# A change to a kernel

A Trainium2 kernel in raw Bass. Each change is traced through the code before it is run; then its result is given, and at the end why.

## The inputs

From the reference program:

~~~python
D_MODEL = 1024
BATCH = 1
SEQ = 256
DEPTH = 1
DEC_BATCH = 1
DEC_SEQ = 1024
PAST_LEN = 128
D_RNN = D_MODEL // 2
N_RNN_HEADS = 8
RNN_HEAD_DIM = D_RNN // N_RNN_HEADS
CONV_RNN_WIDTH = 4
LRU_C = 8.0
D_CONV = D_MODEL // 2
CONV_WIDTH = 31
D_IN = 2 * D_RNN + 2 * D_CONV
N_MEM = 256
N_XHEADS = 4
XHEAD_DIM = D_MODEL // N_XHEADS
N_PEER_HEADS = 8
N_KEYS = 128
N_EXPERTS = N_KEYS * N_KEYS
PEER_TOPK = 16
D_QUERY = 256
D_SUBKEY = D_QUERY // 2
PEER_BLOCK = 128
EPS = 1e-6
kernel_name = "hybrid_rglru_conformer_peer_encoder"
~~~

The reference program's inputs, by name, type and shape:

~~~text
x_prompt: float32 [1, 256, 1024]
x_sample: float32 [1, 1024, 1024]
mem_prompt: float32 [1, 256, 1024]
mem_sample: float32 [1, 256, 1024]
g_mix: float32 [1, 1024]
w_in: float32 [1, 1024, 2048]
conv4_w: float32 [1, 4, 512]
conv4_b: float32 [1, 512]
lru_wa: float32 [1, 2, 8, 64, 64]
lru_ba: float32 [1, 2, 8, 64]
lru_wx: float32 [1, 2, 8, 64, 64]
lru_bx: float32 [1, 2, 8, 64]
lru_lam: float32 [1, 2, 512]
conv31_w: float32 [1, 31, 512]
conv31_b: float32 [1, 512]
conv_ln_g: float32 [1, 512]
conv_ln_b: float32 [1, 512]
g_out_rnn: float32 [1, 512]
g_out_conv: float32 [1, 512]
w_out: float32 [1, 1024, 1024]
g_xattn: float32 [1, 1024]
g_mem: float32 [1, 1024]
w_xq: float32 [1, 1024, 1024]
w_xkv: float32 [1, 1024, 2048]
w_xo: float32 [1, 1024, 1024]
g_peer: float32 [1, 1024]
w_pq: float32 [1, 1024, 2048]
peer_sub_keys: float32 [1, 8, 2, 128, 128]
peer_u: float32 [1, 16384, 1024]
peer_v: float32 [1, 16384, 1024]
g_final: float32 [1024]
~~~

## The kernel

This version passes the check below. Parts that the changes do not touch are left out, as marked.

~~~python
import concourse.bass as bass
from concourse import mybir
from contextlib import ExitStack
P = 128
D = 1024
KD = D // P
SEQ = (256, 1024)
T = sum(SEQ)
NB = T // P
NBG = (SEQ[0] // P, SEQ[1] // P)
NMEM = 256
MB = NMEM // P
# ... lines 13 to 18 left out
PICKS = PH * TOPK
# ... lines 20 to 29 left out
for _n, _w in COLS:
    COL[_n] = NCOL
# ... lines 32 to 59 left out
RU, RU_ALL = 5, 7
RV = 8
VG = RV // 4
ZN = 4
ZW = 64
TURN = 6
TURNS = PICKS / TURN
GROUP = 4
TT = PICKS // GROUP
Q = 4
QP = PICKS // Q
ND = 2
NG = NB - ND
# ... lines 73 to 87 left out
def paced(n):
    lo = (1.5, 11.3)[n]
    at = lambda turn: lo + 0.57 * (turn - 3)
    return {name: tuple(at(x) for x in turn) if isinstance(turn, tuple) else at(turn) for name, turn in STEADY.items()}
PACED = [paced(0), paced(1)]
def places():
    whole, done, out = sum(LENGTH[kind] for kind, _ in STEPS), 0, []
    for kind, i in STEPS:
        at = done / whole * sum(WINDOW_LENGTH.values())
        for w in sorted(WINDOW_LENGTH):
            if at < WINDOW_LENGTH[w]:
                out.append((w, at / WINDOW_LENGTH[w] * TURNS, kind, i))
                break
            at -= WINDOW_LENGTH[w]
        done += LENGTH[kind]
    return out
PLACES = places()
def steps_in(w):
    return [(turn, kind, i) for window, turn, kind, i in PLACES if window == w]
WIDE_U = 3 * PICKS
LENT_FROM, LENT_TO = PICKS + 4, PICKS + 72
def u_ring(n):
    own = list(range(RU))
    if n < LENT_FROM:
        return own
    if n < 2 * PICKS:
# ... lines 114 to 122 stand in the diff
    return slots[:n + 1].count(slots[n])
RNN_AT = 6
ACTS0_AT, ROUTE1_AT, PLACE_AT = 14, 8, 8
Z_GROUPS = 13
DOTS_FROM, DOTS_TO = 6, 180
DOTS = dict(first=66, center=67, scale=70, glue=71, roots=74, mix=94, norm1=98, h1=100, top=104, probs=105,
            add=110, norm2=111, h2=113, q=(118, 120, 124, 126))
TAPS = dict(center=2, scale=10, glue=14, roots=22, mix=74, norm1=88, h1=92, top=104, probs=107, add=122, norm2=125,
            h2=129, q=(139, 139, 144, 144))
MEANS1, VARIANCES1, SUMS1 = 5, 9, 14
NEAR, FAR = 4 * P, SEQ[1]
SLICES = [(0, 0, 256), (1, 0, 128), (1, 128, 128), (1, 256, 128), (1, 384, 128), (1, 512, 256), (1, 768, 256)]
def taker(job):
    return "dve" if job[:2] == ("z", "a") else "act"
def taken(m, n, engine):
    return len(m.tiles) * sum(taker(j) == engine for j in JOBS[:n + 1])
def z_groups(n):
    return 0 if n <= ACTS0_AT else Z_GROUPS * (n - ACTS0_AT) // (len(JOBS) - ACTS0_AT)
def beside(dots):
    return max(Z_GROUPS, dots // GROUP - 1)
def b_groups(n):
    if n < SUMS1:
        return beside(DOTS["first" if n < MEANS1 else "center" if n < VARIANCES1 else "scale"])
    lo, hi = beside(DOTS["roots"]), beside(DOTS["mix"])
    return lo + (hi - lo) * (n - SUMS1) // (len(B_JOBS) - 1 - SUMS1)
# ... lines 148 to 154 stand in the diff
        self.rows = [(self.first + i) * P for i in range(self.nb)] + [T + (2 * g + i) * P for i in range(MB)]
        self.tiles = [(lo, min(BANK, self.T - lo)) for lo in range(0, self.T, BANK)]
        for_group = lambda name: sem(f"{name}_{g}")
        self.std_ready, self.rstd_ready, self.xn_ready = (for_group(n) for n in ("std_ready", "rstd_ready", "xn_ready"))
        self.tr_done, self.ht_ready, self.tile_done = (for_group(n) for n in ("tr_done", "ht_ready", "tile_done"))
        self.act_took, self.dve_took = for_group("act_took"), for_group("dve_took")
        self.pads_ready, self.gm_load, self.wo_load = (for_group(n) for n in ("pads_ready", "gm_load", "wo_load"))
        self.b_done, self.b_took, self.b_store = for_group("b_done"), for_group("b_took"), [sem(f"b_store{i}") for i in range(5 * g)]
        self.out_done, self.out_took = for_group("out_done"), for_group("out_took")
        self.feed, self.slot = FEED[g], FED_SLOT[g]
        self.x_again = [[sem(f"x_again{i}{h}_{g}") for h in range(2)] for i in range(2 * g)]
        self.x1_store = [[sem(f"x1_store{i}{h}_{g}") for h in range(2)] for i in range(2 * g)]
class Again:
    def __init__(self, sem, past):
        self.sem, self.past = sem, past
    def at(self, n):
        return self.past + n
class Attention:
    def __init__(self, xc, ac, bc, turned, scored, logits):
        self.XC, self.AC, self.BC, self.turned, self.scored, self.logits = xc, ac, bc, turned, scored, logits
def build(nc, a):
# ... lines 176 to 183 left out
    h_d = nc.dram_tensor("h_scratch", (NG, P, D), f32).ap()
    ht_d = nc.dram_tensor("ht_scratch", (ND, P, KD, P), f32).ap()
    ctx = ExitStack()
    with ctx:
# ... lines 188 to 197 left out
        IDX = [sb(f"IDX{i}", PICKS, u32)[:, :] for i in range(2)]
# ... lines 199 to 201 left out
        ACTS, ACTT = sb("ACTS", PICKS)[:, :], sb("ACTT", P)[:, :]
# ... lines 203 to 207 left out
        UR, VR = 0, RU * D
        H_AT = VR + RV * D
        SET_AT = H_AT + 2 * D
        QK_AT = SET_AT + 3 * D
        VO_AT = QK_AT + KD * D
# ... lines 213 to 218 left out
        u_slot = [cut(UR + r * D, D) for r in range(RU)]
        v_slot = [cut(VR + r * D, D) for r in range(RV)]
        H = [cut(H_AT + i * D, D) for i in range(2)]
# ... lines 222 to 226 left out
        u_slot += H
        UT = [cut(QK_AT + i * D, D) for i in range(4)]
        VT = [cut(QK_AT + (4 + i) * D, D) for i in range(4)]
        HT = cut(VO_AT, ND * D)
        ht = HT.rearrange("p (k t) -> p k t", k=KD)
# ... lines 232 to 238 left out
        XC, AC, BC = (cut(SET_AT + i * D, D) for i in range(3))
        HS = [cut(VO_AT + 6 * D, D), XC]
        first = Attention(XC, AC, BC, bank(4, 2), bank(6, 2), bank(4, 2))
        side = Attention(*(cut(VR + i * D, D) for i in (4, 5, 6)), bank(0, 2), bank(2, 2), bank(0, 2))
        later = Attention(XC, AC, BC, bank(6, 2), bank(6, 2), bank(6, 2))
# ... lines 244 to 249 left out
        def h_at(b):
            return H[0] if b == 0 else HS[b % 2] if b >= DENSE_FROM else bank(2 if b % 2 else 4, 2)
        SV, SIF = XC[:, 0:256], XC[:, 256:512]
        CV, I0, I1, E0 = (XC[:, 512 + i * 128:640 + i * 128] for i in range(4))
# ... lines 254 to 270 left out
        m0.WO = u_slot[:RU] + [H[0], cut(VR + 7 * D, D), take(D)]
# ... lines 272 to 274 left out
        m0.HT = take(KD * SEQ[0]).rearrange("p (k t) -> p k t", k=KD)
# ... lines 276 to 285 left out
        m0.xtile = lambda b, half: (XC if b == 0 else side.XC)[:, half * BANK:(half + 1) * BANK]
# ... lines 287 to 294 left out
        E2 = take(D)
# ... lines 296 to 299 left out
        m1.HT = QK.rearrange("p (k t) -> p k t", k=KD)
        m1.KV = cut(QK_AT, KD * NMEM)
        m1.MT = [t.rearrange("p (k t) -> p k t", k=4) for t in (E2, XS0)]
        m1.TH, m1.TQ, m1.TX, m1.TB = XC, AC, BC, XS1
        m1.WO = [m1.AF, m1.AB, m1.A2, m1.XR[0], m1.XR[1], H[1], E2, XS1]
        m1.RING = [cut(VO_AT + i * D, 2 * D) for i in (0, 2)]
        m1.xs = [m1.AF, m1.AB, m1.A2]
        m1.junk = m1.XR[0]
        subk = [XS1, m1.TS]
        QPT = [m1.XR[1][:, i * BANK:(i + 1) * BANK] for i in range(2)]
        w_stage = [cut(VO_AT + i * D, D) for i in (4, 5, 6)]
        w_bank = lambda n: bank(4 + n % 2)
        m1.SQ = [m1.AF, m1.AB, m1.A2, m1.TQ]
        m1.zbank = lambda n, t: bank(4 + (2 * n + t) % 4)
        m1.turn_bank = lambda i: bank(6, 2)
        m1.b_bank = lambda n: bank(6 + n % 2)
        m1.rnn_col = bank(5)[:, 320:328]
        m1.out_bank = lambda b, half: bank(6 + half)
        m1.xtile = lambda b, half: (XC if b == 0 else XS0 if b % 2 else H[0])[:, half * BANK:(half + 1) * BANK]
        stage = [BC[:, 0:BANK], BC[:, BANK:], AC[:, BANK:], XS0[:, 0:BANK], XS0[:, BANK:]]
        lent = m1.WO[0:4]
        def index_bank(b):
            return bank((4, 1, 7)[min(b, 2)])[:, 0:P]
# ... lines 323 to 329 stand in the diff
            return b if b < NG - 1 else NB - 1 if b == NG - 1 else b - 1
        def g_final(b):
            return BC
        groups = (m0, m1)
        def xp4(i):
            g, lo, n = SLICES[i]
            m = groups[g]
            return cut(m.xp_at, CH * m.pitch).rearrange("p (c w) -> p c w", c=CH)[:, :, lo:lo + n]
        def ts4(i):
            g, lo, n = SLICES[i]
            return (AC if i == 1 else groups[g].TS)[:, 0:CH * n].rearrange("p (c w) -> p c w", c=CH)
        def deviations(i):
            return groups[SLICES[i][0]].TH2[:, 0:SLICES[i][2]]
        def stat_bank(i, n):
            return bank((0, 4)[i] + n if i < 2 else 2 + n)
        def conv_col(i):
            return stat_bank(i, 1)[:, 300:300 + SLICES[i][2] // P]
        def conv_rr(i):
            g, lo, n = SLICES[i]
            at = NB + groups[g].first + lo // P
# ... lines 350 to 366 left out
        IDX += [ones512[:, :].bitcast(u32), col("conv31_w", 0, P).bitcast(u32)]
        IDXT += [cut(SPARE + i * P, P).bitcast(u32) for i in range(2)] + [OI[1][:, 0:P].bitcast(u32)]
        GAT += [cut(SPARE + (2 + i) * P, P) for i in range(2)] + [OI[0][:, 0:P]]
        IDX = [IDX[i] for i in (0, 1, 0, 1, 0, 2, 1, 3)]
# ... lines 371 to 403 left out
        u_load = [sem(f"u_load{r}") for r in range(RU_ALL)]
        v_load = [sem(f"v_load{r}") for r in range(VG)]
        dot_ready, gelu_ready, a_ready, a_turned, at_ready = (sem(n) for n in
            ("dot_ready", "gelu_ready", "a_ready", "a_turned", "at_ready"))
        z_zero, z_ready, v_used = sem("z_zero"), sem("z_ready"), sem("v_used")
        x2t_load, gf_load, y_added, ss3, y_ready2, y_store = (sem(n) for n in
            ("x2t_load", "gf_load", "y_added", "ss3", "y_ready2", "y_store"))
# ... lines 411 to 425 left out
        def _(sp):
            sp.dma_start(cols[:, :], a["cols"]).then_inc(s_cols, 16)
            def load_x(m, i):
# ... lines 429 to 431 left out
                sp.dma_start(m.xs[i % n], a["xm"][m.rows[i]:m.rows[i] + P, :]).then_inc(m.x_load[i % n], 16)
            def wait_item(m, kind, i):
# ... lines 434 to 436 left out
                elif kind == "w":
                    sp.wait_ge(w_done, 4 * (i + 1))
                elif kind == "pq":
# ... lines 440 to 443 left out
            def load_item(m, j):
                s = m.slot[j]
                held = former(m.slot, j)
# ... lines 447 to 460 left out
            def load_again(m, b):
                for half in range(2):
                    if m.g == 1 and b >= 3:
                        sp.wait_ge(m.x1_store[b % 2][half], 16 * stored(b - 2))
                    src = a["xm"][m.rows[b]:m.rows[b] + P, half * BANK:(half + 1) * BANK]
                    sp.dma_start(m.xtile(b, half), src).then_inc(m.x_again[b % 2 * m.g][half], 16)
            def stored(b):
                return (b + 1) // 2
            def store_x1(b):
                for half in range(2):
                    sp.wait_ge(m1.out_took, 4 * b + 3 + half)
                    dst = x1_d[m1.rows[b]:m1.rows[b] + P, half * BANK:(half + 1) * BANK]
                    sp.dma_start(dst, m1.xtile(b, half)).then_inc(m1.x1_store[b % 2][half], 16)
            def flat(x):
                return x.rearrange("p k n -> p (k n)")
            def load_x1(b):
                sp.wait_ge(idxt_ready, b)
                for half in range(2):
                    sp.wait_ge(m1.x1_store[b % 2][half], 16 * stored(b - 2))
                sp.dma_start(XC, x1_d[b * P:(b + 1) * P, :]).then_inc(x1_load, 16)
            def store_x2(b):
                sp.wait_ge(x2_ready, b + 1)
# ... lines 483 to 491 stand in the diff
                sp.dma_start(x2_tile(b), x2_d[b * P:(b + 1) * P, :])\
                  .then_inc(last_load.sem if b == NB - 1 else x2t_load, 16)
            def store_h(b):
                sp.wait_ge(hk_ready, b - 4)
                sp.dma_start(h_d[b], AC).then_inc(hk_store, 16)
            def load_h(b):
                sp.wait_ge(hk_store, 16 * (b - 4))
                if b == 5:
                    sp.wait_ge(y_store, 16 * 3)
                elif b == 7:
                    sp.wait_ge(idxt_ready, NB)
                sp.dma_start(E2 if b == 5 else HS[b % 2], h_d[b]).then_inc(hd_load[b // 7].sem, 16)
            def store_ht(b):
                sp.wait_ge(h2_ready, b + 1)
                sp.dma_start(ht_d[b - NG], BC.rearrange("p (k t) -> p k t", k=KD)).then_inc(ht_store.sem, 16)
            def load_ut(c):
                if c >= 4:
                    sp.wait_ge(ua_done.sem, ua_done.at(c - 3))
                sp.dma_start(UT[c % 4], a["ut"][c]).then_inc(ut_load[c % 4].sem, 16)
# ... lines 511 to 516 left out
            def store_y(b):
                sp.wait_ge(y_ready2, nth_final(b) + 1)
                sp.dma_start(a["out"][b * P:(b + 1) * P, :], x2_tile(b)).then_inc(y_store, 16)
# ... lines 520 to 587 left out
            sp.wait_ge(dot_ready, max(n for n in range(2 * PICKS) if U_SLOT[n] == RU + 1) + 1)
# ... lines 589 to 597 left out
            def load_w(j):
# ... lines 599 to 601 left out
                elif j == KD + 3:
# ... lines 603 to 617 left out
            sp.wait_ge(dot_ready, max(n for n in range(2 * PICKS) if U_SLOT[n] == RU) + 1)
# ... lines 619 to 681 left out
            for w in WINDOW_LENGTH:
                late = [i for turn, kind, i in steps_in(w) if kind == "chunk" and turn > 5]
                for turn, kind, i in steps_in(w):
# ... lines 685 to 689 left out
            load_x2(NG)
            load_x2(NG + 1)
            store_y(NG)
            store_y(NG + 1)
            store_y(NG - 1)
            sp.wait_ge(y_store, 16 * NB)
        @block.gpsimd
        def _(g):
# ... lines 698 to 710 left out
            def gather_u(b, k):
# ... lines 712 to 714 left out
                if n >= RU and former(U_SLOT, n) is not None:
                    g.wait_ge(dot_ready, former(U_SLOT, n) + 1)
                if n == LENT_FROM:
                    g.wait_ge(dot_ready, PICKS)
# ... lines 719 to 723 left out
                    g.wait_ge(m1.out_done, 4 * m1.nb)
                if n == DENSE_FROM * PICKS:
                    g.wait_ge(xo_done, NB)
                    g.iota(keys, pattern=[[1, NK]], base=0, channel_multiplier=0,
                           allow_small_or_imprecise_dtypes=True).then_inc(keys_ready.sem, 1)
                g.indirect_dma_start(out=u_slot[U_SLOT[n]], out_offset=None, in_=a["u"],
                                     in_offset=bass.IndirectOffsetOnAxis(ap=IDX[b][:, k:k + 1], axis=0))\
                 .then_inc(u_load[U_SLOT[n]], 16)
            def gather_v(b, tt):
                group = b * TT + tt
                if tt == 0:
                    g.wait_ge(idxt_ready, b + 1)
                if group == 0:
                    g.wait_ge(s_done, 2 * Q)
                    g.wait_ge(x2_store, 32)
                if former(V_SLOT, group) is not None:
                    g.wait_ge(v_used, former(V_SLOT, group) + 1)
                for quad in range(GROUP):
                    tok = quad * 32 + tt
# ... lines 743 to 748 stand in the diff
                for quad in range(GROUP):
                    gather_u(1, tt * GROUP + quad)
                gather_v(0, tt)
            for b in range(2, NG):
                for tt in range(TT):
# ... lines 754 to 761 stand in the diff
            def link(ins):
                own[0] += 1
                ins.then_inc(act_own, 1)
                act.wait_ge(act_own, own[0])
            def squares(m, i):
                act.wait_ge(m.x_load[i % len(m.xs)], 16 * (i // len(m.xs) + 1 + m.g))
                link(act.activation(m.junk, m.xs[i % len(m.xs)], ACT.Square, accum_out=xms[:, i:i + 1]))
                act.activation(xrs[:, i:i + 1], xms[:, i:i + 1], ACT.Sqrt, scale=1.0 / D, bias=eps)\
                   .then_inc(m.std_ready, 1)
            def normed(m, i):
                act.wait_ge(m.rstd_ready, i + 1)
                x = m.xs[i % len(m.xs)]
                act.activation(x, x, ACT.Copy, scale=xrs[:, i:i + 1]).then_inc(m.xn_ready, 1)
            def turned(m, i):
                act.wait_ge(m.tr_done, i + 1)
                for k in range(KD):
                    if i < m.nb:
                        dst, g = m.HT[:, k, i * P:(i + 1) * P], col("g_mix", k)
                    else:
# ... lines 781 to 790 left out
            link(act.activation(c_half[:, 16:24], col("lam", 0, 8), ACT.Abs))
            act.activation(c_half[:, 16:24], c_half[:, 16:24], ACT.Exp, scale=-1.0).then_inc(sp_exp, 1)
            act.wait_ge(const_half, 1)
            def take_job(m, n):
# ... lines 795 to 799 left out
                if job[0] == "gate" and job[1] == "a":
# ... lines 801 to 803 left out
                    elif m.g == 1:
                        act.wait_ge(idx_turned, 2)
                        act.wait_ge(ex_in, 2)
                for t, (lo, size) in enumerate(m.tiles):
# ... lines 808 to 811 left out
                    elif job[0] == "z" and job[1] == "g":
                        ins = act.activation(m.GG[job[2]][:, lo:lo + size], src, ACT.Gelu_apprx_tanh)
                    elif job[0] == "z":
# ... lines 815 to 821 left out
                if job[0] == "gate":
                    _, kind, d, c = job
                    i = d * CH + c
                    if kind == "a":
                        A = m.AF if d == 0 else m.AB
                        act.wait_ge(m.act_took, taken(m, n, "act"))
                        link(act.activation(m.TH[:, 0:m.T], m.TH[:, 0:m.T], ACT.Identity,
                                            scale=sp4[:, i:i + 1], bias=sp4[:, i:i + 1]))
                        link(act.activation(A[:, 0:m.T], m.TH[:, 0:m.T], ACT.Exp, scale=-1.0))
# ... lines 831 to 851 left out
            def take_b(m, n):
# ... lines 853 to 865 left out
                if former(STAGE_SLOT, at) is not None:
                    act.wait_ge(m.b_store[s], 16 * (turns(STAGE_SLOT, at) - 1))
# ... lines 868 to 900 left out
            def silu(i):
# ... lines 902 to 905 left out
                link(ins)
# ... lines 907 to 962 left out
            def front_norm(tiles, n):
                act.activation(tiles.AC, tiles.XC, ACT.Square, accum_out=ms)
# ... lines 965 to 967 left out
                act.activation(tiles.AC, tiles.XC, ACT.Copy, scale=rs).then_inc(front_normed, 1)
            def norm1(b):
                if b < 2:
                    act.wait_ge(m0.out_took, 4 * b + 4)
                elif b == 2:
# ... lines 973 to 1007 left out
            def keep_h(b):
                act.wait_ge(t3_done, b + 1)
                act.activation(H[b], tiles_of(b).scored, ACT.Copy).then_inc(h_ready, 1)
            def place_h():
                act.wait_ge(idx_ready, 2 * Q)
                act.activation(h_at(1), H[1], ACT.Copy).then_inc(h_placed, 1)
# ... lines 1014 to 1016 left out
            def attend(b, upto, at):
# ... lines 1018 to 1024 left out
                if 5 <= b < NG:
                    upto(at["tr"])
                    keep_h2(b)
            def place_h5():
                act.wait_ge(hd_load[0].sem, hd_load[0].at(16))
                act.wait_ge(dot_ready, 4 * PICKS)
                act.activation(h_at(5), E2, ACT.Copy).then_inc(h_placed, 1)
            def dense_exp(e):
                act.wait_ge(dex_in.sem, dex_in.at(e + 1))
                act.activation(GAT[NG + e], GAT[NG + e], ACT.Exp).then_inc(dex_out.sem, 1)
# ... lines 1035 to 1051 left out
            def gelu(b):
                if gelus[0] > b:
                    return
                gelus[0] += 1
                act.wait_ge(ex_in, b + 1)
                act.activation(GAT[b], GAT[b], ACT.Exp).then_inc(ex_out, 1)
                act.wait_ge(dot_ready, (b + 1) * PICKS)
                act.activation(ACTS, DOT[b % 2], ACT.Gelu_apprx_tanh).then_inc(gelu_ready, 1)
# ... lines 1060 to 1063 left out
            def spread(n):
                b, tt = n // TT, n % TT
                if tt == 0:
                    gelu(b)
# ... lines 1068 to 1072 left out
                act.activation(z[:, :, 31], turned[:, :, tt], ACT.Copy).then_inc(z_ready, 1)
# ... lines 1074 to 1078 left out
            def final(b):
                act.wait_ge(y_added, nth_final(b) + 1)
                act.activation(AC, x2_tile(b), ACT.Square, accum_out=fms)
                act.drain()
                act.activation(frs, fms, ACT.Sqrt, scale=1.0 / D, bias=eps).then_inc(ss3, 1)
            def walker(b):
                groups = window_groups(b)
                def upto(turn):
                    n = min(len(groups), int(turn / TURNS * len(groups)))
                    if n:
                        spread_to(min(groups[n - 1] + ZN, groups[-1] + 1))
# ... lines 1090 to 1170 left out
            spread_to(TT)
# ... lines 1172 to 1192 left out
            slice_norm(5)
            upto(SECOND["slice6"][0])
            slice_norm(6)
            upto(TURNS)
            for w in ROUTED:
                upto = walker(w)
                upto(1)
                final(w - 2)
                for b, at in zip(ROUTED[w], PACED):
                    attend(b, upto, at)
                    if b == 6:
                        place_h5()
                if w == 5:
                    upto(PACED[1]["expert"][3])
                    dense_exp(0)
                    dense_exp(1)
                    keep_gates(0)
                    keep_gates(1)
                upto(TURNS)
# ... lines 1212 to 1217 stand in the diff
                    if kind == "build":
                        take_built(i)
                    else:
                        chunk_gelu(i)
                upto(TURNS)
            final(NG)
            final(NG + 1)
            final(NG - 1)
        @block.vector
        def _(v):
            own = [0]
            def link(ins):
                own[0] += 1
                ins.then_inc(dve_own, 1)
                v.wait_ge(dve_own, own[0])
            v.memset(eps, EPS).then_inc(eps_ready, 1)
            def recip_rstd(m, i):
                v.wait_ge(m.std_ready, i + 1)
                v.reciprocal(xrs[:, i:i + 1], xrs[:, i:i + 1]).then_inc(m.rstd_ready, 1)
            def evacuate(m, i):
                v.wait_ge(m.tr_done, i + 1)
                src = m.turn_bank(i).rearrange("p (k t) -> p k t", k=KD)
                if i < m.nb:
                    g = col("g_mix", 0, KD).unsqueeze(2).to_broadcast([P, KD, P])
                    v.tensor_tensor(m.HT[:, :, i * P:(i + 1) * P], src, g, ALU.mult).then_inc(m.ht_ready, 1)
# ... lines 1243 to 1259 left out
            link(v.tensor_scalar(col("conv31_w", 0, TAPS31 * CH), col("conv31_w", 0, TAPS31 * CH), 0.5,
# ... lines 1261 to 1263 left out
            link(v.tensor_scalar(z, e, 2.0, None, ALU.add))
            link(v.reciprocal(z, z))
            link(v.tensor_tensor(z, z, e, ALU.mult))
            link(v.tensor_tensor(z2, z, z, ALU.mult))
            link(v.tensor_scalar(acc, z2, 8.0 / 19, 8.0 / 17, ALU.mult, ALU.add))
            for n in (15, 13, 11, 9, 7, 5, 3, 1):
                link(v.tensor_tensor(acc, acc, z2, ALU.mult))
                link(v.tensor_scalar(acc, acc, 8.0 / n, None, ALU.add))
            link(v.tensor_tensor(acc, acc, z, ALU.mult))
            link(v.tensor_scalar(z2, col("lam", 0, 8), -4.0, 0.0, ALU.mult, ALU.max))
            v.tensor_tensor(sp4, acc, z2, ALU.add).then_inc(const_half, 1)
# ... lines 1275 to 1277 left out
            def ahead(m, n):
                reached[0] = n if m.g else 0
                if m.g == 1 and z_groups(n):
                    dots_to(PICKS + min(PICKS, GROUP * (z_groups(n) + 1)))
            def conv4(m, c, tick):
# ... lines 1283 to 1289 left out
                link(v.tensor_scalar(xr, x[:, 0:m.T], w[0], col("conv4_b", c), ALU.mult, ALU.add))
                tick()
                for j in range(1, TAPS4):
                    ins = v.scalar_tensor_tensor(xr, x[:, j:j + m.T], w[j], xr, ALU.mult, ALU.add)
                    if j < TAPS4 - 1:
                        link(ins)
# ... lines 1296 to 1298 left out
            def glu(m, c, tick):
# ... lines 1300 to 1303 left out
                for t, (lo, size) in enumerate(m.tiles):
                    v.wait_ge(m.tile_done, n * len(m.tiles) + t + 1)
                    src = m.zbank(n, t)[:, 0:size]
                    ins = v.scalar_tensor_tensor(m.CI[c][:, A31 + lo:A31 + lo + size], m.TB[:, lo:lo + size], 1.0, src,
                                                 ALU.add, ALU.mult)
                    ins.then_inc(m.dve_took, 1)
                tick()
            def lru(m, c, d, tick):
# ... lines 1312 to 1317 left out
                v.scalar_tensor_tensor(TQ, A2, 1.0, TQ, ALU.add, ALU.mult).then_inc(q_ready, 1)
                tick()
                v.wait_ge(m.act_took, taken(m, JOBS.index(("gate", "x", d, c)), "act"))
                link(v.scalar_tensor_tensor(TX, TX, 1.0, m.XR[c % 2][:, 0:T], ALU.add, ALU.mult))
                tick()
                v.wait_ge(mult_ready, 2 * CH * m.g + n + 1)
                link(v.tensor_tensor(TX, TX, A2, ALU.mult))
                tick()
                if d == 0:
                    link(v.tensor_tensor_scan(TH, A, TX, 0.0, ALU.mult, ALU.add))
# ... lines 1328 to 1331 left out
                link(v.tensor_tensor_scan(TH[:, ::-1], A[:, ::-1], TX[:, ::-1], 0.0, ALU.mult, ALU.add))
                tick()
                link(v.tensor_tensor(AF, AF, TH, ALU.add))
                tick()
                v.wait_ge(m.act_took, taken(m, JOBS.index(("z", "g", c)), "act"))
                link(v.tensor_tensor(m.GG[c], AF, m.GG[c], ALU.mult))
# ... lines 1338 to 1340 left out
            def tap(m, c, j, lo, hi):
                w = col("conv31_w", j * CH + c)
                x, y = m.CI[c][:, lo + j:hi + j], m.XP[c][:, lo:hi]
                if j == 0:
                    return v.tensor_scalar(y, x, w, col("conv31_b", c), ALU.mult, ALU.add)
                return v.scalar_tensor_tensor(y, x, w, y, ALU.mult, ALU.add)
# ... lines 1347 to 1361 left out
            def taps_to(n):
                while tapped[0] < n:
# ... lines 1364 to 1366 left out
                    if j < TAPS31 - 1:
                        link(ins)
# ... lines 1369 to 1371 left out
            def work_to(taps, dots):
                first, at = tapped[0], picked[0]
                for i in range(first + 1, taps + 1):
                    taps_to(i)
                    dots_to(at + (dots - at) * (i - first) // (taps - first))
                dots_to(dots)
            def mixer(m, tick):
                conv4(m, 0, tick)
                conv4(m, 1, tick)
                dots_to(PICKS)
                keep_index(1)
                for c in range(CH):
# ... lines 1384 to 1388 left out
                    if m.g == 1 and c == 0:
                        dots_to(PICKS)
# ... lines 1391 to 1398 left out
            def scale(i):
                x, n = xp4(i), SLICES[i][2]
                v.wait_ge(sd_ready, i + 1)
                link(v.reciprocal(deviations(i), deviations(i)))
                v.wait_ge(csq_ready, i + 1)
                v.tensor_tensor(x, x, deviations(i).unsqueeze(1).to_broadcast([P, CH, n]), ALU.mult).then_inc(cn_ready, 1)
            def glue(i):
                x = xp4(i)
                v.wait_ge(ct_ready, i + 1)
                v.scalar_tensor_tensor(x, ts4(i), 1.0, x, ALU.add, ALU.mult).then_inc(cs_ready, 1)
            def roots(i):
# ... lines 1410 to 1414 left out
                link(v.reciprocal(conv_rr(i), conv_rr(i)))
            def mix_unit(m, b, grp, half):
# ... lines 1417 to 1424 left out
                v.scalar_tensor_tensor(x, m.out_bank(b, half), rr[:, i:i + 1], x,
                                       ALU.mult, ALU.add).then_inc(m.out_took, 1)
            def mix_out(m, b, between):
                for n in range(4):
                    if n:
                        between()
                    mix_unit(m, b, n // 2, n % 2)
            def pick(b, k):
                n = b * PICKS + k
                if k == 0 and b == 0:
                    v.wait_ge(h_ready, 1)
                elif k == 0 and b == 1:
                    v.wait_ge(h_placed, 1)
                elif k == 0 and b == 5:
                    v.wait_ge(h_placed, 2)
                elif k == 0 and b >= DENSE_FROM:
                    v.wait_ge(hd_load[b // 7].sem, hd_load[b // 7].at(16 if b == 7 else 32))
                elif k == 0:
                    v.wait_ge(t3_done, b + 1)
                u = u_slot[U_SLOT[n]]
                v.wait_ge(u_load[U_SLOT[n]], 16 * turns(U_SLOT, n))
# ... lines 1446 to 1455 stand in the diff
                if q == 0:
                    v.wait_ge(x2_store, 16 * (b + 1))
                if q == 0 and 5 <= b < NG:
                    v.wait_ge(hk_store, 16 * (b - 4))
                src = score_bank(b, q)
                sets = [(4 * q + j, src[:, j * NK:(j + 1) * NK], AC[:, j * NK:(j + 1) * NK]) for j in range(4)]
                for m, s, _ in sets:
                    v.max(SV[:, m * 16:m * 16 + 8], s)
                v.drain()
                for m, s, w in sets:
                    v.max_index(SI[:, m * 16:m * 16 + 8], SV[:, m * 16:m * 16 + 8], s)
                    ins = v.match_replace(w, SV[:, m * 16:m * 16 + 8], s, -3e38)
                ins.then_inc(s_read, 1)
                v.drain()
                for m, _, w in sets:
                    v.max(SV[:, m * 16 + 8:m * 16 + 16], w)
                v.drain()
                for m, _, w in sets:
                    v.max_index(SI[:, m * 16 + 8:m * 16 + 16], SV[:, m * 16 + 8:m * 16 + 16], w)
            def cand_top(h0):
# ... lines 1476 to 1480 left out
                v.tensor_tensor(both[:, :, 0:TOPK], follow, lead[:, :, 0:1].to_broadcast([P, 2, TOPK]), ALU.add)
                v.tensor_tensor(both[:, :, TOPK:].rearrange("p h (i j) -> p h i j", j=SHORT),
                                lead[:, :, 1:].unsqueeze(3).to_broadcast([P, 2, TOPK - 1, SHORT]),
                                follow[:, :, 0:SHORT].unsqueeze(2).to_broadcast([P, 2, TOPK - 1, SHORT]), ALU.add)
# ... lines 1485 to 1499 left out
            def expert_side(side, q):
# ... lines 1501 to 1509 left out
                v.tensor_reduce(dst, oh, X, ALU.add)
                v.drain()
            def experts(b, q):
# ... lines 1513 to 1525 left out
                v.scalar_tensor_tensor(I1[:, part], I0[:, part], -float(SHORT), I1[:, part], ALU.mult, ALU.add)
                v.tensor_scalar(I0[:, part], I0[:, part], -1.0, 0.0, ALU.add, ALU.max)
# ... lines 1528 to 1530 left out
                ins = v.scalar_tensor_tensor(E0[:, part], E0[:, part], float(NK), I1[:, part], ALU.mult, ALU.add)
                if b >= NG:
# ... lines 1533 to 1535 left out
                v.tensor_copy(IDX[b][:, part], E0[:, part]).then_inc(idx_ready, 1)
            def heads(t):
                return t.rearrange("p (h k) -> p h k", h=PH)
            def gate_in(b):
                v.tensor_tensor(heads(GAT[b]), heads(CV), heads(CV)[:, :, 0:1].to_broadcast([P, PH, TOPK]),
                                ALU.subtract).then_inc(ex_in if b < NG else dex_in.sem, 1)
            def scale_gates(b):
                v.tensor_reduce(hs, heads(GAT[b]), X, ALU.add)
# ... lines 1544 to 1548 left out
            def dense_gates(e):
                v.wait_ge(dex_out.sem, dex_out.at(e + 1))
                scale_gates(NG + e).then_inc(dg_ready.sem, 1)
                idx = IDXT[NG + e]
# ... lines 1553 to 1557 left out
                v.scalar_tensor_tensor(JT[e], IT[e], -float(NK), JT[e], ALU.mult, ALU.add)
# ... lines 1559 to 1578 left out
            def scale_acts(b):
# ... lines 1580 to 1583 left out
                v.tensor_tensor(ACTS, ACTS, GAT[b], ALU.mult).then_inc(a_ready, 1)
# ... lines 1585 to 1612 left out
            def add_attention(b):
                tiles = tiles_of(b)
                v.wait_ge(xo_done, b + 1)
                v.tensor_tensor(tiles.XC, tiles.XC, tiles.scored, ALU.add).then_inc(x2_ready, 1)
# ... lines 1617 to 1626 left out
                norm1(b)
                h1(b)
                upto(at["soft"])
                row_max(b)
                probs(b)
                upto(at["x2"])
                add_attention(b)
                norm2(b)
                upto(at["tr"])
                h2(b)
            def route(b, upto, at):
                for q in range(Q):
                    upto(at["top"][q])
                    top16(b, q)
                    upto(at["cand"][q])
                    cand_top(2 * q)
                    upto(at["expert"][q])
                    experts(b, q)
                gate_in(b)
            def keep_index(b):
# ... lines 1647 to 1661 stand in the diff
                v.wait_ge(gf_load, 16 * min(b + 1, 5))
                v.drain()
                v.scalar_tensor_tensor(x2_tile(b), x2_tile(b), frs, g_final(b), ALU.mult, ALU.mult).then_inc(y_ready2, 1)
            def no_tick():
                return
            ticks = [0]
            def tick():
                ticks[0] += 1
                if picked[0] < PICKS:
                    dots_to(min(picked[0] + 3, PICKS))
                share = (ticks[0] - DOTS_FROM) / (DOTS_TO - DOTS_FROM)
                if picked[0] >= PICKS:
                    share = int(PICKS * min(max(share, 0), 1))
                    if reached[0] < len(JOBS):
                        share = min(share, GROUP * (z_groups(reached[0]) + 2))
# ... lines 1677 to 1683 stand in the diff
                cand_top(2 * q)
                experts(b, q)
            filled = [0] * CH
            summed = [0] * CH
            def prompt_taps(chunks, n):
                for _ in range(n):
                    open_chunks = [c for c in range(chunks) if filled[c] < TAPS31]
                    if not open_chunks:
                        return
                    c = min(open_chunks, key=lambda c: summed[c])
                    if filled[c]:
                        v.wait_ge(dve_own, summed[c])
                    else:
                        v.wait_ge(m0.dve_took, c + 1)
                    ins = tap(m0, c, filled[c], 0, m0.T)
                    filled[c] += 1
                    if filled[c] == TAPS31:
                        ins.then_inc(conv_ready, 1)
                    else:
                        ins.then_inc(dve_own, 1)
# ... lines 1704 to 1719 left out
            def choose_with(b, q, n):
                top16(b, q)
                dots_to(picked[0] + n)
                cand_top(2 * q)
                dots_to(picked[0] + n)
                experts(b, q)
                dots_to(picked[0] + n)
            def pad_conv():
# ... lines 1728 to 1732 left out
                link(ins)
# ... lines 1734 to 1761 left out
            dots_to(12)
            cand_top(4)
            dots_to(15)
            experts(0, 2)
            dots_to(18)
# ... lines 1767 to 1771 left out
            dots_to(20)
# ... lines 1773 to 1775 left out
            dots_to(23)
# ... lines 1777 to 1779 left out
            dots_to(26)
# ... lines 1781 to 1784 left out
            dots_to(30)
            for q in range(Q):
# ... lines 1787 to 1789 left out
                dots_to(picked[0] + 5)
# ... lines 1791 to 1793 left out
                dots_to(picked[0] + 5)
# ... lines 1795 to 1797 left out
                dots_to(picked[0] + 5)
            gate_in(1)
            mixer(m1, tick)
            def first_tick():
                left = PICKS + DOTS["first"] - picked[0]
                dots_to(picked[0] + (left > 0))
# ... lines 1804 to 1806 left out
            def taps_and_dot():
                work_to(tapped[0] + 4, picked[0] + 1)
# ... lines 1809 to 1826 left out
            reach("add")
# ... lines 1828 to 1836 left out
            dots_to(2 * PICKS)
            keep_index(2)
            tapped_first = tapped[0]
            def upto(turn):
                share = min(1, turn / SECOND["taps"])
                work_to(tapped_first + int((2 * TAPS31 * CH - tapped_first) * share),
                        2 * PICKS + min(PICKS, int(turn * TURN)))
# ... lines 1844 to 1847 left out
            dot = lambda: dots_to(min(picked[0] + 1, 3 * PICKS))
# ... lines 1849 to 1898 left out
                choose(3, q)
            gate_in(3)
            upto(TURNS)
            keep_index(3)
            for w in ROUTED:
                upto = walker(w)
                upto(1 / 3)
                scale_acts(w - 1)
                upto(2 / 3)
                final_add(w - 2)
                upto(1.4)
                final_gain(w - 2)
                for b, at in zip(ROUTED[w], PACED):
                    attend(b, upto, at)
                    route(b, upto, at)
                    keep_index(b)
                if w == 5:
                    dense_gates(0)
                    dense_gates(1)
# ... lines 1918 to 1924 stand in the diff
                for n, (turn, kind, i) in enumerate(steps_in(w)):
                    upto(turn)
                    if n == 4:
                        final_gain(w - 2)
                    if kind == "build":
                        one_hots(i)
                    else:
                        gate_chunk(i)
                upto(TURNS)
            final_add(NG)
            final_gain(NG)
            final_add(NG + 1)
            final_gain(NG + 1)
            final_add(NG - 1)
            final_gain(NG - 1)
        @block.tensor
        def _(t):
            t.wait_ge(ident_ready, 4)
            def turn_block(m, i):
                t.wait_ge(m.xn_ready, i + 1)
# ... lines 1945 to 1955 left out
            def z_job(m, n):
# ... lines 1957 to 1966 left out
                for i, (lo, size) in enumerate(m.tiles):
# ... lines 1968 to 1974 left out
                    if job[0] == "z":
                        for k in range(KD):
                            ins = t.matmul(dst[:, 0:size], w[:, k * P:(k + 1) * P], m.HT[:, k, lo:lo + size],
# ... lines 1978 to 2002 left out
            def b_job(m, n):
# ... lines 2004 to 2016 left out
                elif kind == "qk":
# ... lines 2018 to 2058 left out
            def means(i):
# ... lines 2060 to 2064 left out
                if i >= 2:
                    t.wait_ge(dot_ready, 2 * PICKS)
# ... lines 2067 to 2135 left out
            def accumulate(n):
                b, tt = n // TT, n % TT
                if tt == 0:
                    turn_acts(b)
                    t.wait_ge(idxt_ready, b + 1)
                    if b >= 1:
                        t.wait_ge(y_added, b)
                t.wait_ge(z_ready, n + 1)
                t.wait_ge(v_load[V_SLOT[n]], 64 * turns(V_SLOT, n))
                z = n % ZN * GROUP * ZW + 31 - tt
                for half in range(2):
                    for quad in range(GROUP):
                        ins = t.matmul(ACC[32 * quad:32 * quad + 32, half * BANK:(half + 1) * BANK],
                                       ZB[:, z + quad * ZW:z + quad * ZW + 32],
                                       v_slot[V_SLOT[n] * GROUP + quad][:, half * BANK:(half + 1) * BANK],
                                       start=tt == 0, stop=tt == TT - 1)
# ... lines 2152 to 2158 left out
            def turn_acts(b):
                t.wait_ge(a_ready, b + 1)
# ... lines 2161 to 2167 left out
                t.transpose(turned_acts(b), ACTS, ident[:, :]).then_inc(a_turned, 1)
# ... lines 2169 to 2182 left out
            def rows(w):
# ... lines 2184 to 2221 left out
            def project(b):
# ... lines 2223 to 2225 left out
                for half in range(2):
                    product(xo_done if half else None, tiles.scored[:, half * BANK:(half + 1) * BANK], tiles.BC, rows(vo), half)
# ... lines 2228 to 2255 left out
            def scores(b, half):
# ... lines 2257 to 2260 left out
                product(sc_done if half else None, tiles.scored[:, half * BANK:(half + 1) * BANK], tiles.BC, rows(qk), half)
# ... lines 2262 to 2265 left out
            def attended(b, half):
# ... lines 2267 to 2272 left out
                w = rows(vo)[0:4] + lent if b == 2 else rows(vo)
# ... lines 2274 to 2278 left out
            def turn_h(b):
                tiles = tiles_of(b)
                t.wait_ge(h2_ready, b + 1)
                if 2 <= b < 5:
                    t.wait_ge(dot_ready, (b - 1) * PICKS)
# ... lines 2284 to 2286 left out
            def attend(b, upto, at):
# ... lines 2288 to 2301 left out
                if b < NG:
                    turn_h(b)
            def score(b, q):
# ... lines 2305 to 2307 left out
                if q == 0 and b >= NG:
                    t.wait_ge(h2_ready, b + 1)
                if q == 0 and 5 <= b < NG:
# ... lines 2311 to 2313 left out
                product(s_done, score_bank(b, q), tiles.BC, rows(wp[q // 2]), q % 2)
# ... lines 2315 to 2327 left out
            def turn_gates(e):
                t.wait_ge(dg_ready.sem, dg_ready.at(e + 1))
                t.wait_ge(idxt_ready, NB)
                t.transpose(bank(6 + e)[:, 0:P], GAT[NG + e], ident[:, :]).then_inc(dg_turned.sem, 1)
# ... lines 2332 to 2365 left out
            def walker(b):
                groups = window_groups(b)
                def upto(turn):
                    n = min(len(groups), int(turn / TURNS * len(groups)))
                    if n:
                        acc_to(groups[n - 1] + 1)
# ... lines 2372 to 2449 left out
            acc_to(beside(DOTS["add"]))
# ... lines 2451 to 2459 left out
            acc_to(TT)
# ... lines 2461 to 2530 left out
            for w in WINDOW_LENGTH:
                upto = walker(w)
                upto(1)
                for turn, kind, i in steps_in(w):
                    upto(turn)
# ... lines 2536 to 2547 left out
def kernel(**inputs):
# ... lines 2549 to 2555 left out
    cols = np.concatenate([channels(x[k][0]) for k in (
        "g_mix", "g_mem", "g_xattn", "g_peer", "conv4_w", "conv4_b", "lru_ba", "lru_bx", "lru_lam",
        "conv31_w", "conv31_b", "conv_ln_g", "conv_ln_b", "g_out_rnn", "g_out_conv")], axis=1)
# ... lines 2559 to 2588 left out
~~~

## The check

Each version is built for the chip and then run in the instruction-level simulator with its race detector on. The run must end, and the outputs must be finite and agree with the reference within bounds. A version can fail by a data race, a semaphore race, a deadlock, NaN or inf, wrong values, a read of memory that it has not written, or a refusal by the build. The simulator fills memory that was never written with NaN and refuses most reads of bytes that still belong to an earlier tile.

## Change 1, to the kernel above

~~~diff
--- before.py
+++ after.py
@@ -114,9 +114,9 @@
         return own + [RU, RU + 1] if n < LENT_TO else own + [RU]
     return own if n < WIDE_U else own + [RU, RU + 1]
 U_SLOT = []
-for _n in range(NG * PICKS):
+for _n in range((NG + 1) * PICKS):
     U_SLOT.append(min(u_ring(_n), key=lambda s: max((i for i in range(_n) if U_SLOT[i] == s), default=-1)))
-V_SLOT = [n % VG for n in range(NG * TT)]
+V_SLOT = [n % VG for n in range((NG - 1) * TT)]
 def former(slots, n):
     return max((i for i in range(n) if slots[i] == slots[n]), default=None)
 def turns(slots, n):
@@ -148,7 +148,7 @@
 def slice_of(m, b):
     return max(i for i, (g, lo, _) in enumerate(SLICES) if g == m.g and lo <= b * P)
 def window_groups(b):
-    return [(b - 1) * TT + tt for tt in range(TT)]
+    return [(b - 1) * TT + tt for tt in range(TT if b < NG else 0)]
 class Group:
     def __init__(self, g, sem):
         self.g, self.T, self.nb, self.first = g, SEQ[g], NBG[g], g * NBG[0]
@@ -323,7 +323,7 @@
         def turned_acts(b):
             return (bank(7) if b >= DENSE_FROM - 1 else bank(6) if b else ACC)[:, 0:P]
         def x2_tile(b):
-            return H[0] if b == 0 else XC if b == NG else HT[:, 0:D] if b == NG + 1 else E2
+            return H[0] if b == 0 else HT[:, (b - NG) * D:(b - NG + 1) * D] if b >= NG else E2
         def sums(b):
             return ACC if b < NG else bank(2 + 2 * (b - NG), 2)
         def nth_final(b):
@@ -483,9 +483,7 @@
                 sp.dma_start(x2_d[b * P:(b + 1) * P, :], tiles_of(b).XC).then_inc(x2_store, 16)
             def load_x2(b):
                 sp.wait_ge(x2_store, 16 * (b + 1))
-                if b == NG:
-                    sp.wait_ge(dot_ready, NG * PICKS)
-                elif b > NG:
+                if b >= NG:
                     sp.wait_ge(ua_done.sem, ua_done.at(NK))
                 elif b >= 2:
                     sp.wait_ge(y_store, 16 * b)
@@ -743,6 +741,12 @@
                     g.indirect_dma_start(out=v_slot[V_SLOT[group] * GROUP + quad], out_offset=None, in_=a["v"],
                                          in_offset=bass.IndirectOffsetOnAxis(ap=IDXT[b][:, tok:tok + 1], axis=0))\
                      .then_inc(v_load[V_SLOT[group]], 16)
+            def gather_last(k):
+                n = NG * PICKS + k
+                g.wait_ge(dot_ready, former(U_SLOT, n) + 1)
+                g.indirect_dma_start(out=u_slot[U_SLOT[n]], out_offset=None, in_=a["v"],
+                                     in_offset=bass.IndirectOffsetOnAxis(ap=IDX[NG - 1][:, k:k + 1], axis=0))\
+                 .then_inc(u_load[U_SLOT[n]], 16)
             for k in range(PICKS):
                 gather_u(0, k)
             for tt in range(TT):
@@ -754,8 +758,8 @@
                     for quad in range(GROUP):
                         gather_u(b, tt * GROUP + quad)
                     gather_v(b - 1, tt)
-            for tt in range(TT):
-                gather_v(NG - 1, tt)
+            for k in range(PICKS):
+                gather_last(k)
         @block.scalar
         def _(act):
             own = [0]
@@ -1212,6 +1216,8 @@
             for w in WINDOW_LENGTH:
                 upto = walker(w)
                 upto(1)
+                if w == NG:
+                    gelu(NG - 1)
                 final(w - 2)
                 for turn, kind, i in steps_in(w):
                     upto(turn)
@@ -1446,10 +1452,24 @@
                 v.scalar_tensor_tensor(out=u, in0=u, scalar=1.0, in1=h_at(b),
                                        op0=ALU.mult, op1=ALU.mult, accum_out=DOT[b % 2][:, k:k + 1])\
                  .then_inc(dot_ready, 1)
+            def add_last(k):
+                n = NG * PICKS + k
+                rows, total = u_slot[U_SLOT[n]], HS[k % 2]
+                v.wait_ge(u_load[U_SLOT[n]], 16 * turns(U_SLOT, n))
+                if k == 0:
+                    v.wait_ge(a_ready, NG)
+                if k < 2:
+                    v.tensor_scalar(total, rows, ACTS[:, k:k + 1], None, ALU.mult).then_inc(dot_ready, 1)
+                    return
+                v.wait_ge(dot_ready, n - 1)
+                v.scalar_tensor_tensor(total, rows, ACTS[:, k:k + 1], total, ALU.mult, ALU.add).then_inc(dot_ready, 1)
             picked = [0]
             def dots_to(n):
                 while picked[0] < n:
-                    pick(picked[0] // PICKS, picked[0] % PICKS)
+                    if picked[0] < NG * PICKS:
+                        pick(picked[0] // PICKS, picked[0] % PICKS)
+                    else:
+                        add_last(picked[0] - NG * PICKS)
                     picked[0] += 1
             def top16(b, q):
                 v.wait_ge(s_done, Q * b + (q + 1))
@@ -1647,15 +1667,18 @@
                 v.wait_ge(idx_turned, b + 1)
                 v.tensor_copy(IDXT[b], index_bank(b)).then_inc(idxt_ready, 1)
             def final_add(b):
-                if b < NG:
+                if b < NG - 1:
                     v.wait_ge(v_used, (b + 1) * TT)
-                else:
+                elif b >= NG:
                     v.wait_ge(vd_done.sem, vd_done.at(NK))
                 if b < NB - 1:
                     v.wait_ge(x2t_load, 16 * (b + 1))
                 else:
                     v.wait_ge(last_load.sem, last_load.at(16))
-                v.tensor_tensor(x2_tile(b), x2_tile(b), sums(b), ALU.add).then_inc(y_added, 1)
+                if b == NG - 1:
+                    v.wait_ge(dot_ready, (NG + 1) * PICKS)
+                    link(v.tensor_tensor(x2_tile(b), x2_tile(b), HS[0], ALU.add))
+                v.tensor_tensor(x2_tile(b), x2_tile(b), HS[1] if b == NG - 1 else sums(b), ALU.add).then_inc(y_added, 1)
             def final_gain(b):
                 v.wait_ge(ss3, nth_final(b) + 1)
                 v.reciprocal(frs, frs)
@@ -1677,7 +1700,7 @@
                     dots_to(PICKS + share)
             def walker(b):
                 def upto(turn):
-                    dots_to(min(NG, b) * PICKS + (min(PICKS, int(turn * TURN)) if b < NG else 0))
+                    dots_to(b * PICKS + min(PICKS, int(turn * TURN)))
                 return upto
             def choose(b, q):
                 top16(b, q)
@@ -1918,7 +1941,8 @@
                 upto(TURNS)
             for w in WINDOW_LENGTH:
                 upto = walker(w)
-                upto(1 / 3)
+                if w < NG:
+                    upto(1 / 3)
                 scale_acts(w - 1)
                 upto(2 / 3)
                 final_add(w - 2)
~~~

### Trace

1. The hunks, in order:
   - `U_SLOT` grows to (8+1)*128 = 1152 entries, and `V_SLOT` shrinks to 7*32 = 224.
   - `window_groups(8)` becomes empty.
   - `x2_tile(8)` moves from `XC` to `HT[:, 0:D]`, and `x2_tile(9)` moves to `HT[:, D:2D]`.
   - `load_x2(8)` waits on `ua_done` instead of `dot_ready`.
   - GpSimd replaces `gather_v(7, tt)` with `gather_last(k)`, which reads rows of `a["v"]` into u slots.
   - ScalarE calls `gelu(NG - 1)` in window 8.
   - VectorE gains `add_last`, writing `HS[0]` and `HS[1]` and incrementing `dot_ready`, and `dots_to` dispatches to it.
   - `final_add(7)` sums the two `HS` tiles.
   - The vector `walker` no longer clamps at NG, and window 8 skips `upto(1 / 3)`.

2. Constants: NB = 10, NG = 8, PICKS = 128, TT = 32. The final calls after the windows are 8, 9, 7, and the windows call `final_add(w - 2)`, so the last window is w = 8 and finishes block 6.

3. Slots. From n = 384, `u_ring` is slots 0-4 plus 5 and 6, seven in least-recently-used order. For n = 1024 the former user is 1017, so `gather_last(0)` waits `dot_ready` >= 1018. For n = 1151 the former is 1144, and the wait is 1145. Each `pick` writes its slot in place and each `add_last` reads it; both increment `dot_ready` on completion, so a refill follows the last access. `u_load` then climbs by 16 per turn with one DMA in flight per semaphore, because the next gather follows the dot that waited for the previous load. That matches the Trainium skill's DMA page, which wants one semaphore per in-flight slot.

4. Index operand. `IDX[7]` maps to base entry 3, the `conv31_w` columns, already read by `gather_u(7, k)`. `IDX` has eight entries and no printed line writes entry 3 after `experts(7, q)`; blocks 8 and 9 branch at `if b >= NG:`. Gathering per k with partition as token gives v[idx[token, k]], which pairs with `ACTS[:, k:k + 1]`, still untransposed. The mathematics matches the former sum over picks.

5. Does the GpSimd queue block? `gather_v(6, 31)` is group 223 on slot 1, whose former is 221, so it waits `v_used` >= 222, which TensorE reaches in window 7. The later `gather_last` waits only on dots. No `V_SLOT` index of 224 or above is used.

6. ScalarE in window 8: `walker(8)` has no groups, so n = 0 and `groups[-1]` is not evaluated. `gelu(7)` then waits `ex_in` 8 and `dot_ready` 1024 and writes `ACTS`. Could it overwrite block 6's activations before `turn_acts(6)` transposes them? ScalarE issued `spread` for groups up to 223 in window 7, and those copy `turned[:, :, tt]`, which derives from that transpose. The exact wait lies in left-out lines, but the copied data cannot exist before `a_turned` reaches 7. The order holds through that chain.

7. VectorE in window 8. Window 7 ended at 7*128 + 128 = 1024 dots. `scale_acts(7)` now comes first, then `upto(2 / 3)` gives 1024 + 4. With `upto(1 / 3)` left in, `add_last(0)` would wait `a_ready` 8 before `scale_acts(7)` is issued; `if w < NG:` removes that cycle. ScalarE issues `gelu(7)` before `final(6)`, and VectorE issues `scale_acts(7)` before `final_add(6)`, so the chain gelu, acts, add, final runs forward.

8. Accumulation by hand:
   - k = 0, n = 1024: waits its load and `a_ready` 8, writes `HS[0]`.
   - k = 1: writes `HS[1]`.
   - k = 2, n = 1026: waits `dot_ready` 1025, so index 1024 has completed; reads and writes `HS[0]`.
   - k = 64, n = 1088: waits 1087, so index 1086, the prior even pick, is done.
   - k = 127, n = 1151: waits 1150, covering index 1149.

   The VectorE page warns that its flush does not make a read after write safe; each such read here has a semaphore wait.

9. `HS[1]` is `XC`, which held h(7). Could k = 1 overwrite it under `pick(7, 127)`? That reader is index 1023 on the same engine, two instructions earlier. The skill calls VectorE a strict FIFO whose next op does not start until the pipe empties; its warnings concern reads of a previous write. Here the earlier instruction reads and the later one writes, so the read comes first. `HS[0]` last held h(6), finished by dot 896. No later printed line loads `XC`, because x2(8) has moved.

10. Is `HS[0]` shared with the dense windows' tiles? It starts at VO_AT + 6D, outside `HT` (VO_AT to VO_AT + 2D) and the UT/VT rings (QK_AT to VO_AT). Some dense tiles are defined in left-out lines, so full disjointness cannot be shown; the printed extents do not touch.

11. x2 loads. `HT` holds the transposed dense h with k in the free dimension, so both halves are read until the last UT chunk. `load_x2(8)` and `load_x2(9)` both wait `ua_done.at(NK)`, which covers each half. Removing the dot wait exposes nothing, since `XC` is no longer a destination. On `x2t_load`, `load_x2(7)` needs `y_store` 112, hence after `final_add(6)` passed 112. `final_add(8)` waits 144, the total of all nine loads, before `final_add(7)` asks for 128. An early count cannot satisfy a wait wrongly.

12. `final_add(7)`: no `v_used` wait is needed, as no accumulation of block 7 exists. `dot_ready` 1152 covers `HS[0]` (index 1150) and `HS[1]` (index 1151); the final `upto(TURNS)` reaches that count in program order. The first add into `E2` is linked through `dve_own` before the second reads `E2`. `y_added` still rises once per block, and `final(7)` waits its tenth.

13. Operands and PSUM. `tensor_scalar` and `scalar_tensor_tensor` take [128, 1024] SBUF tiles with a [128, 1] scalar, all starting at partition 0, so the quadrant hang condition does not arise. TensorE stops accumulating at group 223, and `final_add(6)` waits `v_used` 224 before reading `ACC`. Visible `v_used` waits never exceed 224. `y_added` on TensorE is waited up to 6.

14. Weighing: the riskiest new access is the write and in-place update of `XC` and `HS[0]` in window 8. It is closed by `v.wait_ge(dot_ready, n - 1)`, the wait of `add_last(0)` for `a_ready` 8, and the moved `x2_tile(8)`. The remaining doubt is an unseen dense tile on `HS[0]` or an unseen wait counting block 7's spreads. The printed lines show neither, so a pass is forecast.

Verdict before the run: it passes the check (chance of passing: 82 in 100).

### Result

The version passed the check. It also gave the right result on a Trainium2 chip.

## Why change 1 passed

A near version deadlocked:

~~~text
DeadlockException: Deadlock detected!
simulate(): machine quiescent with 42 timeline(s) still parked — deadlock:
  core 0 I-10753: parked on SemWait { wait: SyncWait { sync_type: semaphore, id: 248, ant_name: Some("y_added"), wait_mode: sem_ge_imm, wait_value: Some(7), wait_reg: None }, receive_overhead_ns: 8 }
  core 0 I-18261: parked on SemWait { wait: SyncWait { sync_type: semaphore, id: 240, ant_name: Some("a_ready"), wait_mode: sem_ge_imm, wait_value: Some(8), wait_reg: None }, receive_overhead_ns: 7 }
[cut]
~~~

From that version to this one:

~~~diff
--- before.py
+++ after.py
@@ -1942,5 +1942,6 @@
             for w in WINDOW_LENGTH:
                 upto = walker(w)
-                upto(1 / 3)
+                if w < NG:
+                    upto(1 / 3)
                 scale_acts(w - 1)
                 upto(2 / 3)
~~~

The easiest place to break is VectorE's own order in window 8. `add_last(0)` holds `v.wait_ge(a_ready, NG)`, a wait for 8, and the eighth increment comes from `scale_acts(7)` on the same in-order queue. The wait must therefore be issued after `scale_acts(w - 1)`. `if w < NG:` ensures that: with w = 8, nothing precedes `scale_acts(7)`, and `upto(2 / 3)` then issues the first four `add_last` calls.

In the near version `upto(1 / 3)` ran first, so `dots_to(1026)` reached `add_last(0)` at once. The message shows an instruction parked on `a_ready` with value 8, most likely this wait. The other, on `y_added` with value 7, is most likely ScalarE's `final(6)`: `final_add(6)`, which gives that increment, stood behind the blocked VectorE wait. The message does not name the engines.

The deciding rule comes from the code and the message: a queue cannot pass a wait whose only increment it issues later.

The new running sums hold because `v.wait_ge(dot_ready, n - 1)` makes each update wait until pick n - 2, the last writer of its tile, has completed. The VectorE page says the pipeline flush does not make such a read safe.

The trace in hindsight. The forecast was right. Step 7 decided it, naming the exact cycle that the near version ran into, and step 8 closed the running sums.

Step 9 is false in "two instructions earlier": 1025 is two dot indices after 1023, but `scale_acts(7)` is issued between them. Step 9 also leaned on queue order where a wait is visible: `add_last(0)` needs `a_ready` 8, and `gelu(7)` waits for `dot_ready` 1024, although the `gelu_ready` wait linking them is in left-out lines. Its statement that the next op does not start until the pipe empties is too strong: the same VectorE page adds that a next op that is not held starts earlier.

Step 6 rested on a left-out `a_turned` wait, and step 10 on unseen dense tiles. The pass found no conflict there in the simulator, and the chip run gave the right result.

To carry over. When work that consumes a semaphore is appended to an engine whose own queue also produces that semaphore, check in every window, the last included, that the producing call is issued before the first wait.
